# A change to a kernel

A Trainium2 kernel in Tile for eight cores. Each change is traced through the code before it is run; then its result is given, and at the end why.

## The inputs

From the reference program:

~~~python
D_MODEL = 1024
BATCH = 1
SEQ = 2048
DEPTH = 1
D_MIX = D_MODEL
HEAD_DIM = 64
W_A = D_MIX // 4
W_B = D_MIX // 4
W_C = D_MIX - W_A - W_B
N_HEADS_A = W_A // HEAD_DIM
N_Q_HEADS = W_C // HEAD_DIM
GQA_GROUP = 4
N_KV_HEADS = N_Q_HEADS // GQA_GROUP
KV_W = N_KV_HEADS * HEAD_DIM
CHUNK = 128
CONV_WIDTH = 31
CONV_PAD = CONV_WIDTH // 2
WINDOW = 128
BLOCK = 128
N_BUCKETS = 32
MAX_DISTANCE = 128
LN_EPS = 1e-5
NEG_INF = -1e30
DEEPNORM_ALPHA = (2 * DEPTH) ** 0.25
DEEPNORM_BETA = (8 * DEPTH) ** -0.25
SPLITS = (W_A, W_A, W_A,
          W_B, W_B, W_B,
          W_C, KV_W, KV_W, W_C)
D_IN = 3 * W_A + 3 * W_B + 2 * W_C + 2 * KV_W
kernel_name = 'hybrid_gmlp_conformer_swa_deepnorm'
_drawn_inputs = setup_float32
def setup_float32(seed: int = 0) -> dict:
    key = jax.random.key(0)
    ks = jax.random.split(key, 20)
    f32 = jnp.float32
    nrm = lambda k, shape: jax.random.normal(k, shape, f32)
    return {
        'x': nrm(ks[0], (BATCH, SEQ, D_MODEL)),
        'ln_in_g': 1.0 + 0.05 * nrm(ks[1], (D_MODEL,)),
        'ln_in_b': 0.02 * nrm(ks[2], (D_MODEL,)),
        'w_in': nrm(ks[3], (DEPTH, D_MODEL, D_IN)) * D_MODEL ** -0.5,
        'gmlp_ln_g': 1.0 + 0.05 * nrm(ks[4], (DEPTH, W_A)),
        'gmlp_ln_b': 0.02 * nrm(ks[5], (DEPTH, W_A)),
        'w_spatial': nrm(ks[6], (DEPTH, N_HEADS_A, CHUNK, CHUNK)) * CHUNK ** -0.5,
        'b_spatial': 1.0 + 0.1 * nrm(ks[7], (DEPTH, N_HEADS_A, CHUNK)),
        'conv_w': nrm(ks[8], (DEPTH, CONV_WIDTH, W_B)) * CONV_WIDTH ** -0.5,
        'conv_b': 0.02 * nrm(ks[9], (DEPTH, W_B)),
        'conv_ln_g': 1.0 + 0.05 * nrm(ks[10], (DEPTH, W_B)),
        'conv_ln_b': 0.02 * nrm(ks[11], (DEPTH, W_B)),
        'attn_sink': 0.5 * nrm(ks[12], (DEPTH, N_Q_HEADS)),
        'rel_bias': 0.5 * nrm(ks[13], (N_BUCKETS, N_Q_HEADS)),
        'w_out': nrm(ks[14], (DEPTH, D_MIX, D_MODEL)) * (D_MIX ** -0.5) * DEEPNORM_BETA,
        'post_ln_g': 1.0 + 0.05 * nrm(ks[15], (DEPTH, D_MODEL)),
        'post_ln_b': 0.02 * nrm(ks[16], (DEPTH, D_MODEL)),
    }
def setup_float32(seed=0):
    import zlib
    import numpy as np
    out = dict(_drawn_inputs(seed))
    spreads = {}
    factors = {'gmlp_ln_g': 8.0,
     'gmlp_ln_b': 45.328,
     'b_spatial': 5.95,
     'conv_b': 8.0,
     'conv_ln_g': 8.0,
     'conv_ln_b': 43.067,
     'attn_sink': 64.0,
     'rel_bias': 5.396,
     'post_ln_b': 2.861}
    for name, (base, spread) in spreads.items():
        noise = np.random.default_rng([zlib.crc32(name.encode()), seed]).standard_normal(out[name].shape)
        drawn = base * np.exp(spread * noise) if base else spread * noise
        out[name] = __import__('jax').numpy.asarray(drawn.astype(out[name].dtype))
    for name, factor in factors.items():
        out[name] = (out[name] * factor).astype(out[name].dtype)
    return out
def setup_inputs():
    return {k: jnp.asarray(v).astype(jnp.bfloat16) for k, v in setup_float32(0).items()}
~~~

## The kernel

This version passes the check below. Lines that stand in the diff are not repeated here, as marked.

~~~python
import contextlib
import math
import ml_dtypes
import numpy as np
import concourse.bass as bass
from concourse import mybir
from concourse.libnrt import PhysicalAddress, get_dma_mask_from_physical, logical_to_physical_core_id
F32 = mybir.dt.float32
BF = mybir.dt.bfloat16
ACT = mybir.ActivationFunctionType
OP = mybir.AluOpType
# ... lines 12 to 19 stand in the diff
    n = abs(rel)
    if n < 8:
        b = n
    else:
        v = np.float32(np.log(np.float32(n) / np.float32(8.0))) / np.float32(math.log(128 / 8)) * np.float32(8)
        b = min(8 + int(v), 15)
    return b + (16 if rel > 0 else 0)
def kernel(tc, ins, outs):
    nc = tc.nc
    out = outs[0]
    x = ins["x"][0]
    w_in = ins["w_in"][0]
    w_out = ins["w_out"][0]
    bf = ml_dtypes.bfloat16
    ident_np = np.eye(128, dtype=np.float32)
    c_np = np.zeros((128, 288), np.float32)
    c_np[:, 0:128] = ident_np
    c_np[:, 128:256] = ident_np[:, ::-1]
    c_np[:, 256:288] = np.tile(np.eye(32, dtype=np.float32), (4, 1))
    c_bf = nc.inline_tensor(c_np.astype(bf), name="cmat")
    oh = np.zeros((33, 512), np.float32)
    for j in range(511):
        rel = j - 255
        if abs(rel) <= 128:
            oh[_bucket(rel), j] = 1.0
        else:
            oh[32, j] = NEG
    oh[32, 511] = NEG
    oh_d = nc.inline_tensor(oh.astype(bf), name="onehot")
    with (
        tc.sbuf_pool(name="sb", bufs=1) as sb,
        tc.sbuf_pool(name="wk", bufs=2) as wk,
        tc.psum_pool(name="ps", bufs=1) as ps,
        tc.tile_pool(name="dr", bufs=1, space=bass.MemoryType.DRAM) as dr,
    ):
        def ptile(tag, bufs, shape, dt=F32):
            return ps.tile(shape, dt, name=tag, tag=tag, bufs=bufs)
        def pA(shape, dt=F32):
            return ptile("pA", 3, shape, dt)
        mm = nc.tensor.matmul
        order = contextlib.ExitStack()
        order.enter_context(tc.manual_schedule())
        xs = sb.tile([128, 2, 1024], BF, name="xs")
        cm = sb.tile([128, 288], BF, name="cm")
        ident = cm[:, 0:128]
        jrev = cm[:, 128:256]
        eye32 = cm[:, 256:288]
        oht = sb.tile([33, 512], BF, name="oht")
        rb = sb.tile([33, 8], BF, name="rb")
        sink = sb.tile([128, 8], BF, name="sink")
        vrow = sb.tile([32, 128], BF, name="vrow")
# ... lines 71 to 77 stand in the diff
            nc.sync.dma_start(out=wt[:, :, a:b], in_=wv[:, :, a:b])
        def frow(q, r0, nm):
            a = ins[nm]
            a = a if len(a.shape) == 1 else a[0]
            n = a.shape[0] // 128
            q.dma_start(out=vrow[r0:r0 + n, :], in_=a.rearrange("(k p) -> k p", p=128))
        for i in range(2):
            nc.sync.dma_start(out=xs[:, i, :], in_=x[i * 128:(i + 1) * 128, :])
        nc.scalar.dma_start(out=cm[:], in_=c_bf[:, :])
        frow(nc.scalar, 0, "ln_in_g")
        frow(nc.scalar, 8, "ln_in_b")
        nc.scalar.dma_start(out=rb[0:32, :], in_=ins["rel_bias"][:, :])
        nc.scalar.dma_start(out=oht[:], in_=oh_d[:, :])
        frow(nc.sync, 16, "conv_b")
        frow(nc.sync, 18, "conv_ln_g")
# ... lines 93 to 98 stand in the diff
        gl0 = sb.tile([128, 1], BF, name="gl0")
        nc.scalar.activation(gl0[:], zt0[:], ACT.Gelu_apprx_tanh)
        mhalf = sb.tile([128, 2], F32, name="mhalf")
# ... lines 102 to 230 stand in the diff
        nc.sync.dma_start(out=wo[64:128, 4:8, :], in_=w_out[768:1024].rearrange("(k p) n -> p k n", p=64))
        gpb = sb.tile([128, 2, 1024], BF, name="gpb")
        nc.sync.dma_start(out=gpb[:, 0, :], in_=ins["post_ln_g"][0].partition_broadcast(128))
        nc.sync.dma_start(out=gpb[:, 1, :], in_=ins["post_ln_b"][0].partition_broadcast(128))
        pu = fproj(0)
        ug = sb.tile([128, 2, 256], BF, name="ug")
        nc.scalar.activation(ug[:], pu[:], ACT.Gelu_apprx_tanh)
        pav = pA([128, 2, 256])
        av = sb.tile([128, 2, 256], BF, name="av")
        for c in range(2):
# ... lines 241 to 262 stand in the diff
        wsT = sb.tile([128, 4, 128], BF, name="wsT")
        nc.scalar.copy(wsT[:], pws[:])
        mvA = sb.tile([128, 2, 2], F32, name="mvA")
        for c in range(2):
            st = wk.tile([128, 6], F32, name="stv")
# ... lines 268 to 280 stand in the diff
                    w0 = 1536 + 256 * g + 64 * t
# ... lines 282 to 293 stand in the diff
                for g in range(2):
                    w0 = 2304 + 256 * g + 64 * t
                    mm(pg[64 * g:64 * g + 64, :], lhsT=wt[:, k, w0:w0 + 64], rhs=xT[:, k, :],
                       start=(k == 0), stop=(k == 7), tile_position=(0, 64 * g), skip_group_check=True)
# ... lines 298 to 448 stand in the diff
~~~

## The check

Each version is built for the chip and then run in the instruction-level simulator with its race detector on. The run must end, and the outputs must be finite and agree with the reference within bounds. A version can fail by a data race, a semaphore race, a deadlock, NaN or inf, wrong values, a read of memory that it has not written, or a refusal by the build. The simulator fills memory that was never written with NaN and refuses most reads of bytes that still belong to an earlier tile. Tile gives a tile its slot at its first write; tiles of one tag take their slots in the order in which the code first writes them, while other ready work may be reordered; a deadlock over slots is found when the kernel is built.

## Change 1, to the kernel above

~~~diff
--- before.py
+++ after.py
@@ -12,8 +12,8 @@
 NEG = -1e30
 EPS = 1e-5
 ALPHA = 2.0 ** 0.25
-SP = mybir.EngineType.SP
 POOL = mybir.EngineType.Pool
+WARM = 40
 def input_shard_spec():
     return {"x": (None, ("core_a", "core_b", "hbm"), None)}
 def _bucket(rel):
@@ -71,7 +71,13 @@
         wl = sb.tile([8, 8, 4, 32], BF, name="wl")
         wt = sb.tile([128, 8, 2816], BF, name="wt")
         wv = w_in.rearrange("(k p) n -> p k n", p=128)
+        bsr = sb.tile([1, 4, 128], BF, name="bsr")
+        wsr = sb.tile([128, 4, 128], BF, name="wsr")
+        gAb = sb.tile([128, 2, 256], BF, name="gAb")
         cw = ins["conv_w"][0]
+        one1 = sb.tile([128, 128], BF, name="one1")
+        nc.gpsimd.memset(one1[:], 1.0)
+        nc.gpsimd.memset(wl[:].rearrange("u g s c -> u (g s c)").bitcast(F32), 0.0)
         nc.vector.memset(vrow[:], 0.0)
         nc.vector.memset(rb[32:33, :], 1.0)
         def wload(a, b):
@@ -93,6 +99,9 @@
         frow(nc.sync, 20, "conv_ln_b")
         wload(2048, 2304)
         nc.scalar.dma_start(out=sink[:], in_=ins["attn_sink"][0].partition_broadcast(128))
+        for s in range(4):
+            nu = 8 if s < 3 else 7
+            nc.sync.dma_start(out=wl[0:nu, :, s, :], in_=cw[s::4].rearrange("u (g c) -> u g c", c=32))
         wload(768, 1280)
         zt0 = sb.tile([128, 1], F32, name="zt0")
         nc.vector.memset(zt0[:], 0.0)
@@ -102,129 +111,144 @@
         nc.gpsimd.memset(mhalf[:], -0.5)
         ones = sb.tile([128, 128], BF, name="ones")
         nc.gpsimd.memset(ones[:], 1.0 / 256.0)
-        one1 = sb.tile([128, 128], BF, name="one1")
-        nc.gpsimd.memset(one1[:], 1.0)
-        nc.gpsimd.memset(wl[:].rearrange("u g s c -> u (g s c)").bitcast(F32), 0.0)
         kvy = sb.tile([128, 4, 288], BF, name="kvy")
         for b in (0, 3):
             nc.gpsimd.memset(kvy[:, b, :], 0.0)
             nc.gpsimd.memset(kvy[:, b, 287:288], NEG)
         nc.gpsimd.memset(kvy[:, 1:3, 286:288], 0.0)
-        pl = pA([8, 512])
-        mm(pl[:], lhsT=rb[:], rhs=oht[:], start=True, stop=True)
-        lin = sb.tile([8, 512], BF, name="lin")
-        nc.scalar.copy(lin[:], pl[:])
-        lind = dr.tile([8, 512], BF, name="lind")
-        nc.sync.dma_start(out=lind[:], in_=lin[:])
-        wload(0, 512)
-        bt = sb.tile([128, 8, 640], BF, name="bt")
-        la = lind[:]
-        nc.sync.dma_start(out=bt[:, :, 128:512], in_=bass.AP(la.tensor, la.offset, [[1, 128], [512, 8], [1, 384]]))
-        for s in range(4):
-            nu = 8 if s < 3 else 7
-            nc.sync.dma_start(out=wl[0:nu, :, s, :], in_=cw[s::4].rearrange("u (g c) -> u g c", c=32))
-        wload(1536, 2048)
-        bsr = sb.tile([1, 4, 128], BF, name="bsr")
-        nc.sync.dma_start(out=bsr[:], in_=ins["b_spatial"][:, :, :])
-        wsr = sb.tile([128, 4, 128], BF, name="wsr")
-        nc.sync.dma_start(out=wsr[:], in_=ins["w_spatial"][0].rearrange("h i j -> i h j"))
-        gAb = sb.tile([128, 2, 256], BF, name="gAb")
-        nc.sync.dma_start(out=gAb[:, 0, :], in_=ins["gmlp_ln_g"][0].partition_broadcast(128))
-        nc.sync.dma_start(out=gAb[:, 1, :], in_=ins["gmlp_ln_b"][0].partition_broadcast(128))
-        wload(2304, 2816)
-        xh = sb.tile([128, 2, 1024], BF, name="xh")
-        xT = sb.tile([128, 8, 256], BF, name="xT")
+        halo = [kvy[:, 0, :], kvy[:, 3, :]]
+        ots = [sb.tile([128, 8, 1024], BF, name=f"ot{c}") for c in range(2)]
+        def zero(c, q):
+            nc.gpsimd.memset(ots[c][:, q, :].bitcast(F32), 0.0)
         def rstd_of(var_ap, n, tag, eps=EPS):
             v = wk.tile([128, n], F32, name=tag + "v")
             nc.vector.tensor_scalar(v[:], var_ap, eps, None, op0=OP.add)
             r = wk.tile([128, n], F32, name=tag + "r")
             nc.gpsimd.tensor_tensor(r[:], v[:], mhalf[:, 0:n], op=OP.pow)
             return r
-        ots = [sb.tile([128, 8, 1024], BF, name=f"ot{c}") for c in range(2)]
-        def zero(c, q):
-            nc.gpsimd.memset(ots[c][:, q, :].bitcast(F32), 0.0)
-        for q in range(5):
-            zero(0, q)
-        mvs = []
-        rs_ = []
-        for i in range(2):
-            st = wk.tile([128, 2, 6], F32, name="st")
-            for h in range(2):
-                nc.vector.bn_stats(st[:, h, :], xs[:, i, h * 512:(h + 1) * 512])
-            mv = wk.tile([128, 2], F32, name="mv")
-            nc.vector.bn_aggr(mv[:], st[:])
-            rs_.append(rstd_of(mv[:, 1:2], 1, "ln"))
-            mvs.append(mv)
-        fv = sb.tile([128, 32], F32, name="fv")
-        for i in range(2):
-            nc.vector.tensor_scalar(xh[:, i, :], xs[:, i, :], mvs[i][:, 0:1], rs_[i][:, 0:1], op0=OP.subtract, op1=OP.mult)
-            if i == 0:
-                pv = pA([128, 32], BF)
-                nc.tensor.transpose(pv[:], vrow[:], ident[0:32, 0:32])
-                nc.vector.tensor_copy(fv[:], pv[:])
-        for i in range(2):
-            pt = pA([128, 8, 128], BF)
+        def phys(arm):
+            rk = arm.logical % 8
+            base = arm.logical - rk
+            return rk, [logical_to_physical_core_id(base + q, arm.node_id_4, trn_type="TRN2") for q in range(8)]
+        def width(a, b):
+            return bin(get_dma_mask_from_physical(a, b)).count("1")
+        yT = sb.tile([128, 8, 256], BF, name="yT")
+        with tc.collective(replica_groups=[list(range(8))], shared_outs=halo, sems=1, alternate_barrier_sems=True) as cc:
+            pwu = pA([128, 128])
+            for q in range(WARM):
+                mm(pwu[:], lhsT=one1[:], rhs=one1[:], start=True, stop=True)
+            pl = pA([8, 512])
+            mm(pl[:], lhsT=rb[:], rhs=oht[:], start=True, stop=True)
+            lin = sb.tile([8, 512], BF, name="lin")
+            nc.scalar.copy(lin[:], pl[:])
+            lind = dr.tile([8, 512], BF, name="lind")
+            nc.sync.dma_start(out=lind[:], in_=lin[:])
+            wload(0, 512)
+            bt = sb.tile([128, 8, 640], BF, name="bt")
+            la = lind[:]
+            nc.sync.dma_start(out=bt[:, :, 128:512], in_=bass.AP(la.tensor, la.offset, [[1, 128], [512, 8], [1, 384]]))
+            nc.sync.dma_start(out=bsr[:], in_=ins["b_spatial"][:, :, :])
+            nc.sync.dma_start(out=wsr[:], in_=ins["w_spatial"][0].rearrange("h i j -> i h j"))
+            nc.sync.dma_start(out=gAb[:, 0, :], in_=ins["gmlp_ln_g"][0].partition_broadcast(128))
+            nc.sync.dma_start(out=gAb[:, 1, :], in_=ins["gmlp_ln_b"][0].partition_broadcast(128))
+            wload(1536, 2048)
+            xh = sb.tile([128, 2, 1024], BF, name="xh")
+            xT = sb.tile([128, 8, 256], BF, name="xT")
+            for q in range(5):
+                zero(0, q)
+            mvs = []
+            rs_ = []
+            for i in range(2):
+                st = wk.tile([128, 2, 6], F32, name="st")
+                for h in range(2):
+                    nc.vector.bn_stats(st[:, h, :], xs[:, i, h * 512:(h + 1) * 512])
+                mv = wk.tile([128, 2], F32, name="mv")
+                nc.vector.bn_aggr(mv[:], st[:])
+                rs_.append(rstd_of(mv[:, 1:2], 1, "ln"))
+                mvs.append(mv)
+            fv = sb.tile([128, 32], F32, name="fv")
+            for i in range(2):
+                nc.vector.tensor_scalar(xh[:, i, :], xs[:, i, :], mvs[i][:, 0:1], rs_[i][:, 0:1], op0=OP.subtract, op1=OP.mult)
+                if i == 0:
+                    pv = pA([128, 32], BF)
+                    nc.tensor.transpose(pv[:], vrow[:], ident[0:32, 0:32])
+                    nc.vector.tensor_copy(fv[:], pv[:])
+            for i in range(2):
+                ptd = pA([128, 5, 128], BF)
+                pta = ptile("pS", 2, [128, 3, 128], BF)
+                src = [ptd[:, k, :] for k in range(5)] + [pta[:, k, :] for k in range(3)]
+                for k in (0, 5, 1, 2, 6, 3, 7, 4):
+                    nc.tensor.transpose(src[k], xh[:, i, k * 128:(k + 1) * 128], ident)
+                for k in (5, 6, 7, 0, 1, 2, 3, 4):
+                    o = xT[:, k, i * 128:(i + 1) * 128]
+                    if k > 4:
+                        nc.scalar.activation(o, src[k], ACT.Identity, bias=fv[:, 8 + k:9 + k], scale=fv[:, k:k + 1])
+                    else:
+                        nc.vector.tensor_scalar(o, src[k], fv[:, k:k + 1], fv[:, 8 + k:9 + k], op0=OP.mult, op1=OP.add)
+            nsink = sb.tile([128, 8], F32, name="nsink")
+            nc.vector.tensor_scalar(nsink[:], sink[:], -1.0, None, op0=OP.mult)
+            gbB = sb.tile([128, 4], F32, name="gbB")
+            nc.vector.tensor_scalar(gbB[:], fv[:, 18:22], 0.25 / ALPHA, None, op0=OP.mult)
+            sh = []
+            for h in range(8):
+                t = sb.tile([128, 385], F32, name=f"sh{h}")
+                nc.gpsimd.tensor_copy(t[:, 384:385], nsink[:, h:h + 1])
+                sh.append(t)
+            pw = pA([128, 8, 8], BF)
+            for g in range(8):
+                nc.tensor.transpose(pw[:, g, :], wl[:, g].rearrange("u s c -> u (s c)"), ident[0:8, 0:8])
+            wcol = sb.tile([128, 64], BF, name="wcol")
+            nc.vector.tensor_scalar(wcol[:], pw[:].rearrange("p g u -> p (g u)"), 0.5, None, op0=OP.mult)
+            w4 = sb.tile([128, 64, 32], BF, name="w4")
+            for q in range(4):
+                qs = slice(q * 16, q * 16 + 16)
+                nc.gpsimd.tensor_tensor(w4[:, qs, :], wcol[:, qs].unsqueeze(2).to_broadcast([128, 16, 32]), eye32.unsqueeze(1).to_broadcast([128, 16, 32]), op=OP.mult)
+            pvv = pA([128, 2, 128])
+            for i in range(2):
+                for k in range(8):
+                    mm(pvv[:, i, :], lhsT=xT[:, k, i * 128:(i + 1) * 128], rhs=wt[:, k, 2176:2304], start=(k == 0), stop=(k == 7))
+            nc.scalar.copy(kvy[:, 1:3, 128:256], pvv[:])
+            pk = pA([128, 2, 128])
             for k in range(8):
-                nc.tensor.transpose(pt[:, k, :], xh[:, i, k * 128:(k + 1) * 128], ident)
-            for k in range(8):
-                o = xT[:, k, i * 128:(i + 1) * 128]
-                if k in (1, 4, 6):
-                    nc.scalar.activation(o, pt[:, k, :], ACT.Identity, bias=fv[:, 8 + k:9 + k], scale=fv[:, k:k + 1])
-                else:
-                    nc.vector.tensor_scalar(o, pt[:, k, :], fv[:, k:k + 1], fv[:, 8 + k:9 + k], op0=OP.mult, op1=OP.add)
-        pvv = pA([128, 2, 128])
-        for i in range(2):
-            for k in range(8):
-                mm(pvv[:, i, :], lhsT=xT[:, k, i * 128:(i + 1) * 128], rhs=wt[:, k, 2176:2304], start=(k == 0), stop=(k == 7))
-        nc.scalar.copy(kvy[:, 1:3, 128:256], pvv[:])
-        pk = pA([128, 2, 128])
-        for k in range(8):
-            mm(pk[:].rearrange("p a b -> p (a b)"), lhsT=wt[:, k, 2048:2176], rhs=xT[:, k, :], start=(k == 0), stop=(k == 7))
-        nc.vector.tensor_copy(kvy[:, 1:3, 0:128], pk[:])
-        def fproj(w0):
-            p = pA([128, 2, 256])
-            for ct in range(2):
-                for k in range(8):
-                    mm(p[:, ct, :], lhsT=wt[:, k, w0 + ct * 128:w0 + ct * 128 + 128], rhs=xT[:, k, :], start=(k == 0), stop=(k == 7))
-            return p
-        y = sb.tile([128, 2, 288], BF, name="y")
-        nc.vector.memset(y[:, :, 286:288], 0.0)
-        pb = fproj(1024)
-        pa = fproj(768)
-        thb = wk.tile([128, 2, 256], BF, name="tha")
-        nc.scalar.activation(thb[:], pb[:], ACT.Tanh, scale=0.5)
-        nc.vector.scalar_tensor_tensor(y[:, :, 15:271], thb[:], 1.0, pa[:], op0=OP.add, op1=OP.mult)
-        nc.gpsimd.tensor_copy(kvy[:, 1, 256:286].rearrange("p (a b) -> p a b", a=2), y[:, :, 15:30])
-        nc.gpsimd.tensor_copy(kvy[:, 2, 256:286].rearrange("p (a b) -> p a b", a=2), y[:, :, 256:271])
-        for q in range(11):
-            zero(*divmod(q + 5, 8))
-        halo = [kvy[:, 0, :], kvy[:, 3, :]]
-        with tc.collective(replica_groups=[list(range(8))], shared_outs=halo, sems=1, alternate_barrier_sems=True) as cc:
+                mm(pk[:].rearrange("p a b -> p (a b)"), lhsT=wt[:, k, 2048:2176], rhs=xT[:, k, :], start=(k == 0), stop=(k == 7))
+            nc.vector.tensor_copy(kvy[:, 1:3, 0:128], pk[:])
+            def fproj(w0):
+                p = pA([128, 2, 256])
+                for ct in range(2):
+                    for k in range(8):
+                        mm(p[:, ct, :], lhsT=wt[:, k, w0 + ct * 128:w0 + ct * 128 + 128], rhs=xT[:, k, :], start=(k == 0), stop=(k == 7))
+                return p
+            y = sb.tile([128, 2, 256], BF, name="y")
+            pb = fproj(1024)
+            pa = fproj(768)
+            thb = wk.tile([128, 2, 256], BF, name="tha")
+            nc.scalar.activation(thb[:], pb[:], ACT.Tanh, scale=0.5)
+            for b, a0 in ((1, 0), (2, 241)):
+                nc.vector.scalar_tensor_tensor(kvy[:, b, 256:286].rearrange("p (a b) -> p a b", a=2), thb[:, :, a0:a0 + 15], 1.0, pa[:, :, a0:a0 + 15], op0=OP.add, op1=OP.mult)
+            nc.vector.scalar_tensor_tensor(y[:], thb[:], 1.0, pa[:], op0=OP.add, op1=OP.mult)
             for arm in tc.SwitchCoreId([POOL]):
-                rk = arm.logical % 8
-                base = arm.logical - rk
-                ph = [logical_to_physical_core_id(base + q, arm.node_id_4, trn_type="TRN2") for q in range(8)]
+                rk, ph = phys(arm)
                 inc = 0
                 for nb, dst, src in ((rk - 1, 0, 1), (rk + 1, 3, 2)):
                     if 0 <= nb < 8:
                         pa_ = PhysicalAddress.from_phys(ph[nb], node_id=arm.node_id_4)
                         cc.remote_dma(kvy[:, dst, :], kvy[:, src, :], remote_sem=cc.sems[0], pid=pa_.pnc, routing_id=pa_.rid,
                                       dma_engine_mask=get_dma_mask_from_physical(arm.pa.phys, ph[nb]))
-                        inc += bin(get_dma_mask_from_physical(ph[nb], ph[rk])).count("1")
+                        inc += width(ph[nb], ph[rk])
                 cc.wait_inc(cc.sems[0], inc, acquire=halo)
-        nc.gpsimd.tensor_copy(y[:, :, 0:15], kvy[:, 3, 256:286].rearrange("p (a b) -> p a b", a=2))
-        nc.gpsimd.tensor_copy(y[:, :, 271:286], kvy[:, 0, 256:286].rearrange("p (a b) -> p a b", a=2))
-        flg = sb.tile([128, 2], F32, name="flg")
-        nc.gpsimd.tensor_copy(flg[:, 0:1], kvy[:, 0, 287:288])
-        nc.gpsimd.tensor_copy(flg[:, 1:2], kvy[:, 3, 287:288])
         yd = dr.tile([256, 288], BF, name="yd")
-        nc.sync.dma_start(out=yd[:].rearrange("(t p) n -> p t n", p=128), in_=y[:])
+        ydv = yd[:].rearrange("(t p) n -> p t n", p=128)
+        nc.sync.dma_start(out=ydv[:, :, 15:271], in_=y[:])
+        nc.sync.dma_start(out=ydv[:, :, 0:15], in_=kvy[:, 3, 256:286].rearrange("p (a b) -> p a b", a=2))
+        nc.sync.dma_start(out=ydv[:, :, 271:286], in_=kvy[:, 0, 256:286].rearrange("p (a b) -> p a b", a=2))
         wload(512, 768)
-        wload(1280, 1536)
         y4 = sb.tile([128, 8, 284], BF, name="y4")
         ya_ = yd[:]
         for s in range(4):
-            nc.sync.dma_start(out=y4[32 * s:32 * s + 32], in_=bass.AP(ya_.tensor, ya_.offset + s, [[288, 32], [288 * 32, 8], [1, 284]]))
+            n4 = 284 if s < 3 else 283
+            nc.sync.dma_start(out=y4[32 * s:32 * s + 32, :, 0:n4], in_=bass.AP(ya_.tensor, ya_.offset + s, [[288, 32], [288 * 32, 8], [1, n4]]))
+        wload(1280, 1536)
+        wload(2304, 2816)
         wo = sb.tile([128, 8, 1024], BF, name="wo")
         nc.sync.dma_start(out=wo[:, 0:4, :], in_=w_out[0:512].rearrange("(k p) n -> p k n", p=128))
         nc.sync.dma_start(out=wo[0:64, 4:8, :], in_=w_out[512:768].rearrange("(k p) n -> p k n", p=64))
@@ -241,22 +265,7 @@
             for k in range(8):
                 mm(pav[:, c, :], lhsT=xT[:, k, c * 128:(c + 1) * 128], rhs=wt[:, k, 256:512], start=(k == 0), stop=(k == 7))
         nc.scalar.activation(av[:], pav[:], ACT.Gelu_apprx_tanh)
-        nsink = sb.tile([128, 8], F32, name="nsink")
-        nc.vector.tensor_scalar(nsink[:], sink[:], -1.0, None, op0=OP.mult)
-        sh = []
-        for h in range(8):
-            t = sb.tile([128, 385], F32, name=f"sh{h}")
-            nc.gpsimd.tensor_copy(t[:, 384:385], nsink[:, h:h + 1])
-            sh.append(t)
-        pw = pA([128, 8, 8], BF)
-        for g in range(8):
-            nc.tensor.transpose(pw[:, g, :], wl[:, g].rearrange("u s c -> u (s c)"), ident[0:8, 0:8])
-        wcol = sb.tile([128, 64], BF, name="wcol")
-        nc.vector.tensor_scalar(wcol[:], pw[:].rearrange("p g u -> p (g u)"), 0.5, None, op0=OP.mult)
-        w4 = sb.tile([128, 64, 32], BF, name="w4")
-        for q in range(4):
-            qs = slice(q * 16, q * 16 + 16)
-            nc.gpsimd.tensor_tensor(w4[:, qs, :], wcol[:, qs].unsqueeze(2).to_broadcast([128, 16, 32]), eye32.unsqueeze(1).to_broadcast([128, 16, 32]), op=OP.mult)
+        nc.scalar.activation(gl0[:], zt0[:], ACT.Exp)
         pws = pA([128, 4, 128], BF)
         for h in range(4):
             nc.tensor.transpose(pws[:, h, :], wsr[:, h, :], ident)
@@ -268,13 +277,8 @@
             nc.vector.bn_stats(st[:], av[:, c, :])
             nc.vector.bn_aggr(mvA[:, c, :], st[:])
         rA = rstd_of(mvA[:, :, 1], 2, "lv")
-        vg = sb.tile([128, 2, 256], BF, name="vg")
-        for c in range(2):
-            nc.vector.tensor_scalar(vg[:, c, :], av[:, c, :], mvA[:, c, 0:1], rA[:, c:c + 1], op0=OP.subtract, op1=OP.mult)
-        nc.gpsimd.tensor_tensor(vg[:], vg[:], gAb[:, 0:1, :].to_broadcast([128, 2, 256]), op=OP.mult)
-        nc.gpsimd.tensor_tensor(vg[:], vg[:], gAb[:, 1:2, :].to_broadcast([128, 2, 256]), op=OP.add)
         qT = sb.tile([128, 4, 2, 128], BF, name="qT")
-        for t in range(4):
+        def qproj(t):
             pq = pA([128, 2, 128])
             for k in range(8):
                 for g in range(2):
@@ -282,12 +286,65 @@
                     mm(pq[64 * g:64 * g + 64].rearrange("p a b -> p (a b)"), lhsT=wt[:, k, w0:w0 + 64], rhs=xT[:, k, :],
                        start=(k == 0), stop=(k == 7), tile_position=(0, 64 * g), skip_group_check=True)
             nc.scalar.activation(qT[:, t, :, ::-1], pq[:], ACT.Copy, scale=0.125)
-        order.close()
-        order.enter_context(tc.manual_schedule(engines={SP}))
+        flg = sb.tile([128, 2], F32, name="flg")
+        nc.gpsimd.tensor_copy(flg[:, 0:1], kvy[:, 0, 287:288])
+        nc.gpsimd.tensor_copy(flg[:, 1:2], kvy[:, 3, 287:288])
+        vg = sb.tile([128, 2, 256], BF, name="vg")
+        qproj(0)
         nc.vector.tensor_scalar(bt[:, :, 512:640], bt[:, :, 128:256], flg[:, 1:2], None, op0=OP.add)
-        nc.vector.tensor_scalar(bt[:, :, 0:128], bt[:, :, 384:512], flg[:, 0:1], None, op0=OP.add)
-        yT = sb.tile([128, 8, 256], BF, name="yT")
+        for c in range(2):
+            nc.vector.tensor_scalar(vg[:, c, :], av[:, c, :], mvA[:, c, 0:1], rA[:, c:c + 1], op0=OP.subtract, op1=OP.mult)
+        nc.gpsimd.tensor_tensor(vg[:], vg[:], gAb[:, 0:1, :].to_broadcast([128, 2, 256]), op=OP.mult)
+        nc.gpsimd.tensor_tensor(vg[:], vg[:], gAb[:, 1:2, :].to_broadcast([128, 2, 256]), op=OP.add)
         cgs = sb.tile([128, 4, 256], BF, name="cgs")
+        jobs = [(c, t) for c in range(2) for t in range(4)]
+        stt = {}
+        def S(j):
+            c, t = jobs[j]
+            w0 = 1 - c
+            b0 = 256 * (1 - c)
+            nm = wk.tile([128, 2], F32, name="nm", bufs=3)
+            rs = wk.tile([128, 2], F32, name="rs", bufs=3)
+            p_sb = wk.tile([128, 2, 385], BF, name="p_sb", bufs=3)
+            pss = []
+            for g in range(2):
+                p = ptile("pS", 2, [128, 3, 128])
+                pss.append(p)
+                mm(p[:], lhsT=qT[64 * g:64 * g + 64, t, c, :], rhs=kvy[64 * g:64 * g + 64, w0:w0 + 3, 0:128], start=True, stop=True)
+            for g in range(2):
+                h = t + 4 * g
+                nc.vector.tensor_tensor_reduce(sh[h][:, 0:384], pss[g][:].rearrange("p a b -> p (a b)"), bt[:, h, b0:b0 + 384], -1.0, nsink[:, h:h + 1], OP.add, OP.min, nm[:, g:g + 1])
+                nc.scalar.activation(p_sb[:, g, :], sh[h][:], ACT.Exp, bias=nm[:, g:g + 1], scale=-1.0, accum_out=rs[:, g:g + 1])
+            stt[j] = [p_sb, rs]
+        def D(j, eng=None):
+            rc = wk.tile([128, 2], F32, name="rc", bufs=3)
+            nc.vector.reciprocal(rc[:], stt[j][1][:])
+            dg = wk.tile([128, 2, 128], BF, name="dg", bufs=3)
+            for g in range(2):
+                (eng or nc.gpsimd).tensor_scalar(dg[:, g, :], jrev, rc[:, g:g + 1], None, op0=OP.mult)
+            stt[j].append(dg)
+        def P(j, both_act=False):
+            p_sb, rs, dg = stt[j]
+            pTs = wk.tile([128, 2, 3, 128], BF, name="pTs", bufs=2)
+            pT = [ptile("pT", 2, [128, 3, 128]) for g in range(2)]
+            for g in range(2):
+                for kb in range(3):
+                    mm(pT[g][:, kb, :], lhsT=p_sb[:, g, kb * 128:(kb + 1) * 128], rhs=dg[:, g, :], start=True, stop=True)
+            if both_act:
+                nc.scalar.copy(pTs[:, 0], pT[0][:])
+            else:
+                nc.vector.tensor_copy(pTs[:, 0], pT[0][:])
+            nc.scalar.copy(pTs[:, 1], pT[1][:])
+            stt[j] = pTs
+        def V(j):
+            c, t = jobs[j]
+            pTs = stt[j]
+            po = ptile("pO", 1, [128, 128])
+            for kb in range(3):
+                for g in range(2):
+                    mm(po[64 * g:64 * g + 64, :], lhsT=kvy[:, 1 - c + kb, 128 + 64 * g:192 + 64 * g], rhs=pTs[:, g, kb, :],
+                       start=(kb == 0), stop=(kb == 2), tile_position=(0, 64 * g), skip_group_check=True)
+            nc.vector.scalar_tensor_tensor(yT[:, 4 + t, c * 128:(c + 1) * 128], po[:], 0.5 / ALPHA, cgs[:, t, c * 128:(c + 1) * 128], op0=OP.mult, op1=OP.mult)
         def cgate(t):
             pg = pA([128, 256])
             for k in range(8):
@@ -298,151 +355,193 @@
             th = wk.tile([128, 256], BF, name="thg")
             nc.scalar.activation(th[:], pg[:], ACT.Tanh, scale=0.5)
             nc.vector.scalar_tensor_tensor(cgs[:, t, :], th[:], 1.0, pg[:], op0=OP.add, op1=OP.mult)
-        def attn(c, t):
-            w0 = 1 if c == 0 else 0
-            b0 = 256 if c == 0 else 0
-            nm = wk.tile([128, 2], F32, name="nm", bufs=4)
-            rs = wk.tile([128, 2], F32, name="rs", bufs=4)
-            p_sb = wk.tile([128, 2, 385], BF, name="p_sb", bufs=3)
-            for g in range(2):
-                h = t + 4 * g
-                pss = ptile("pS", 2, [128, 3, 128])
-                mm(pss[:], lhsT=qT[64 * g:64 * g + 64, t, c, :], rhs=kvy[64 * g:64 * g + 64, w0:w0 + 3, 0:128], start=True, stop=True)
-                nc.vector.tensor_tensor_reduce(sh[h][:, 0:384], pss[:].rearrange("p a b -> p (a b)"), bt[:, h, b0:b0 + 384], -1.0, nsink[:, h:h + 1], OP.add, OP.min, nm[:, g:g + 1])
-                nc.scalar.activation(p_sb[:, g, :], sh[h][:], ACT.Exp, bias=nm[:, g:g + 1], scale=-1.0, accum_out=rs[:, g:g + 1])
-            rc = wk.tile([128, 2], F32, name="rc", bufs=4)
-            nc.vector.reciprocal(rc[:], rs[:])
-            pTs = wk.tile([128, 2, 3, 128], BF, name="pTs", bufs=2)
-            for g in range(2):
-                dg = wk.tile([128, 128], BF, name="dg", bufs=4)
-                nc.vector.tensor_scalar(dg[:], jrev, rc[:, g:g + 1], None, op0=OP.mult)
-                pT = ptile("pT", 2, [128, 3, 128])
-                for kb in range(3):
-                    mm(pT[:, kb, :], lhsT=p_sb[:, g, kb * 128:(kb + 1) * 128], rhs=dg[:], start=True, stop=True)
-                if g == 0:
-                    nc.vector.tensor_copy(pTs[:, g], pT[:])
-                else:
-                    nc.scalar.copy(pTs[:, g], pT[:])
-            po = ptile("pO", 1, [128, 128])
-            for kb in range(3):
-                for g in range(2):
-                    mm(po[64 * g:64 * g + 64, :], lhsT=kvy[:, w0 + kb, 128 + 64 * g:192 + 64 * g], rhs=pTs[:, g, kb, :],
-                       start=(kb == 0), stop=(kb == 2), tile_position=(0, 64 * g), skip_group_check=True)
-            if c == 0:
-                cgate(t)
-            nc.vector.scalar_tensor_tensor(yT[:, 4 + t, c * 128:(c + 1) * 128], po[:], 0.5 / ALPHA, cgs[:, t, c * 128:(c + 1) * 128], op0=OP.mult, op1=OP.mult)
+        agT = sb.tile([128, 2, 256], BF, name="agT")
+        bgT = sb.tile([128, 2, 256], BF, name="bgT")
+        gu = sb.tile([128, 2, 256], BF, name="gu")
         def gate(w0, dst):
             pg = fproj(w0)
             th = wk.tile([128, 2, 256], BF, name="tha")
             nc.scalar.activation(th[:], pg[:], ACT.Tanh, scale=0.5)
             nc.vector.scalar_tensor_tensor(dst[:], th[:], 1.0, pg[:], op0=OP.add, op1=OP.mult)
-        attn(0, 0)
-        attn(0, 1)
-        bgT = sb.tile([128, 2, 256], BF, name="bgT")
-        gate(1280, bgT)
-        pc = pA([128, 2, 256])
-        for ct in range(2):
-            for u in range(8):
-                for i in range(4):
-                    g = ct * 4 + i
-                    mm(pc[32 * i:32 * i + 32, ct, :], lhsT=w4[:, g * 8 + u, :], rhs=y4[:, g, 4 * u:4 * u + 256],
-                       start=(u == 0), stop=(u == 7), tile_position=(0, 32 * i), skip_group_check=True)
+        def spatial():
+            psp = pA([128, 2, 256])
+            for ct in range(2):
+                for c in range(2):
+                    for hf in range(2):
+                        h = 2 * ct + hf
+                        o = psp[64 * hf:64 * hf + 64, ct, c * 128:(c + 1) * 128]
+                        mm(o, lhsT=vg[:, c, h * 64:(h + 1) * 64], rhs=wsT[:, h, :], start=True, stop=False, tile_position=(0, 64 * hf), skip_group_check=True)
+                        mm(o, lhsT=one1[0:1, 0:64], rhs=bsr[0:1, h, :], start=False, stop=True, tile_position=(0, 64 * hf), skip_group_check=True)
+            nc.vector.scalar_tensor_tensor(yT[:, 0:2, :], psp[:], 0.5 / ALPHA, gu[:], op0=OP.mult, op1=OP.mult)
         cv = sb.tile([128, 2, 256], BF, name="cv")
-        for ct in range(2):
-            nc.scalar.activation(cv[:, ct, :], pc[:, ct, :], ACT.Identity, bias=fv[:, 16 + ct:17 + ct])
-        pm = pA([128, 256])
-        for ct in range(2):
-            mm(pm[:], lhsT=ones[:], rhs=cv[:, ct, :], start=(ct == 0), stop=(ct == 1))
         cc_ = sb.tile([128, 2, 256], BF, name="cc_")
-        nc.vector.tensor_tensor(cc_[:], cv[:], pm[:].unsqueeze(1).to_broadcast([128, 2, 256]), op=OP.subtract)
         sq = sb.tile([128, 2, 256], BF, name="sq")
-        nc.scalar.activation(sq[:], cc_[:], ACT.Square)
-        pvr = pA([128, 2])
-        for c in range(2):
+        dB = sb.tile([128, 2, 128], BF, name="dB")
+        cn = sb.tile([128, 2, 256], BF, name="cn")
+        zb = sb.tile([128, 2, 256], BF, name="zb")
+        sz = sb.tile([128, 2, 256], BF, name="sz")
+        def conv():
+            pc = pA([128, 2, 256])
             for ct in range(2):
-                mm(pvr[:, c:c + 1], lhsT=sq[:, ct, c * 128:(c + 1) * 128], rhs=ones[:, 0:1], start=(ct == 0), stop=(ct == 1))
-        rB = rstd_of(pvr[:], 2, "cvr")
-        dB = sb.tile([128, 2, 128], BF, name="dB")
-        for c in range(2):
-            nc.vector.tensor_scalar(dB[:, c, :], ident, rB[:, c:c + 1], None, op0=OP.mult)
-        prb = pA([128, 256])
-        mm(prb[:], lhsT=one1[:], rhs=dB[:].rearrange("p a b -> p (a b)"), start=True, stop=True)
-        cn = sb.tile([128, 2, 256], BF, name="cn")
-        nc.vector.tensor_tensor(cn[:], cc_[:], prb[:].unsqueeze(1).to_broadcast([128, 2, 256]), op=OP.mult)
-        gbB = sb.tile([128, 4], F32, name="gbB")
-        nc.vector.tensor_scalar(gbB[:], fv[:, 18:22], 0.25 / ALPHA, None, op0=OP.mult)
-        zb = sb.tile([128, 2, 256], BF, name="zb")
-        for ct in range(2):
-            nc.vector.tensor_scalar(zb[:, ct, :], cn[:, ct, :], gbB[:, ct:ct + 1], gbB[:, 2 + ct:3 + ct], op0=OP.mult, op1=OP.add)
-        th = wk.tile([128, 2, 256], BF, name="tha")
-        nc.scalar.activation(th[:], zb[:], ACT.Tanh, scale=2.0 * ALPHA)
-        sz = sb.tile([128, 2, 256], BF, name="sz")
-        nc.vector.scalar_tensor_tensor(sz[:], th[:], 1.0, zb[:], op0=OP.add, op1=OP.mult)
-        nc.vector.tensor_tensor(yT[:, 2:4, :], sz[:], bgT[:], op=OP.mult)
-        attn(0, 2)
-        agT = sb.tile([128, 2, 256], BF, name="agT")
-        gate(512, agT)
-        gu = sb.tile([128, 2, 256], BF, name="gu")
-        nc.gpsimd.tensor_tensor(gu[:], ug[:], agT[:], op=OP.mult)
-        psp = pA([128, 2, 256])
-        for ct in range(2):
+                for u in range(8):
+                    for i in range(4):
+                        g = ct * 4 + i
+                        mm(pc[32 * i:32 * i + 32, ct, :], lhsT=w4[:, g * 8 + u, :], rhs=y4[:, g, 4 * u:4 * u + 256],
+                           start=(u == 0), stop=(u == 7), tile_position=(0, 32 * i), skip_group_check=True)
+            for ct in range(2):
+                nc.scalar.activation(cv[:, ct, :], pc[:, ct, :], ACT.Identity, bias=fv[:, 16 + ct:17 + ct])
+        def bmean():
+            pm = pA([128, 256])
+            for ct in range(2):
+                mm(pm[:], lhsT=ones[:], rhs=cv[:, ct, :], start=(ct == 0), stop=(ct == 1))
+            nc.vector.tensor_tensor(cc_[:], cv[:], pm[:].unsqueeze(1).to_broadcast([128, 2, 256]), op=OP.subtract)
+            nc.scalar.activation(sq[:], cc_[:], ACT.Square)
+        def bvar():
+            pvr = pA([128, 2])
             for c in range(2):
-                for hf in range(2):
-                    h = 2 * ct + hf
-                    o = psp[64 * hf:64 * hf + 64, ct, c * 128:(c + 1) * 128]
-                    mm(o, lhsT=vg[:, c, h * 64:(h + 1) * 64], rhs=wsT[:, h, :], start=True, stop=False, tile_position=(0, 64 * hf), skip_group_check=True)
-                    mm(o, lhsT=one1[0:1, 0:64], rhs=bsr[0:1, h, :], start=False, stop=True, tile_position=(0, 64 * hf), skip_group_check=True)
-        nc.vector.scalar_tensor_tensor(yT[:, 0:2, :], psp[:], 0.5 / ALPHA, gu[:], op0=OP.mult, op1=OP.mult)
-        attn(0, 3)
-        def outproj(c):
-            pz = []
-            for n in range(2):
-                pzn = pA([128, 512])
-                pz.append(pzn)
-                for k in range(4):
-                    mm(pzn[:], lhsT=yT[:, k, c * 128:(c + 1) * 128], rhs=wo[:, k, n * 512:(n + 1) * 512], start=(k == 0), stop=False, skip_group_check=True)
-                for k in range(4):
-                    mm(pzn[:, k * 128:(k + 1) * 128], lhsT=xT[:, 4 * n + k, c * 128:(c + 1) * 128], rhs=ident, start=False, stop=False, skip_group_check=True)
-            for k in range(4, 8):
-                for n in range(2):
-                    mm(pz[n][:], lhsT=yT[:, k, c * 128:(c + 1) * 128], rhs=wo[:, k, n * 512:(n + 1) * 512], start=False, stop=(k == 7), skip_group_check=True)
+                for ct in range(2):
+                    mm(pvr[:, c:c + 1], lhsT=sq[:, ct, c * 128:(c + 1) * 128], rhs=ones[:, 0:1], start=(ct == 0), stop=(ct == 1))
+            rB = rstd_of(pvr[:], 2, "cvr")
+            for c in range(2):
+                nc.gpsimd.tensor_scalar(dB[:, c, :], ident, rB[:, c:c + 1], None, op0=OP.mult)
+        def bnorm():
+            prb = pA([128, 256])
+            mm(prb[:], lhsT=one1[:], rhs=dB[:].rearrange("p a b -> p (a b)"), start=True, stop=True)
+            nc.vector.tensor_tensor(cn[:], cc_[:], prb[:].unsqueeze(1).to_broadcast([128, 2, 256]), op=OP.mult)
+            for ct in range(2):
+                nc.vector.tensor_scalar(zb[:, ct, :], cn[:, ct, :], gbB[:, ct:ct + 1], gbB[:, 2 + ct:3 + ct], op0=OP.mult, op1=OP.add)
+            th = wk.tile([128, 2, 256], BF, name="tha")
+            nc.scalar.activation(th[:], zb[:], ACT.Tanh, scale=2.0 * ALPHA)
+            stt["th"] = th
+        def bout():
+            nc.vector.scalar_tensor_tensor(sz[:], stt["th"][:], 1.0, zb[:], op0=OP.add, op1=OP.mult)
+            nc.vector.tensor_tensor(yT[:, 2:4, :], sz[:], bgT[:], op=OP.mult)
+        pz = {}
+        def opk(c, n, ks, stop=False):
+            if (c, n) not in pz:
+                pz[c, n] = pA([128, 512])
+                first = True
+            else:
+                first = False
+            for k in ks:
+                mm(pz[c, n][:], lhsT=yT[:, k, c * 128:(c + 1) * 128], rhs=wo[:, k, n * 512:(n + 1) * 512], start=first, stop=(stop and k == ks[-1]), skip_group_check=True)
+                first = False
+        def opr(c, n):
+            for k in range(4):
+                mm(pz[c, n][:, k * 128:(k + 1) * 128], lhsT=xT[:, 4 * n + k, c * 128:(c + 1) * 128], rhs=ident, start=False, stop=False, skip_group_check=True)
+        zos = [sb.tile([128, 1024], BF, name=f"zo{c}") for c in range(2)]
+        def zstats(c):
             st = wk.tile([128, 2, 6], F32, name="stz")
             for n in range(2):
-                nc.vector.bn_stats(st[:, n, :], pz[n][:])
+                nc.vector.bn_stats(st[:, n, :], pz[c, n][:])
             mv = wk.tile([128, 2], F32, name="mvz")
             nc.vector.bn_aggr(mv[:], st[:])
             r = rstd_of(mv[:, 1:2], 1, "lz", eps=EPS / (ALPHA * ALPHA))
+            return mv, r
+        def nmr_of(mv, r):
             nmr = wk.tile([128, 1], F32, name="nmr")
             nc.vector.scalar_tensor_tensor(nmr[:], mv[:, 0:1], -1.0, r[:], op0=OP.mult, op1=OP.mult)
-            zo = sb.tile([128, 1024], BF, name=f"zo{c}")
+            return nmr
+        def zhalf(c, n, mv, r, nmr, eng):
+            sl = slice(n * 512, (n + 1) * 512)
             zt = wk.tile([128, 512], BF, name="zt")
-            nc.scalar.activation(zt[:], pz[1][:], ACT.Identity, bias=nmr[:, 0:1], scale=r[:, 0:1])
+            nc.scalar.activation(zt[:], pz[c, n][:], ACT.Identity, bias=nmr[:, 0:1], scale=r[:, 0:1])
+            zw = wk.tile([128, 512], BF, name="zw")
+            eng.tensor_tensor(zw[:], zt[:], gpb[:, 0, sl], op=OP.mult)
+            eng.tensor_tensor(zos[c][:, sl], zw[:], gpb[:, 1, sl], op=OP.add)
+        def zhalf_dve(c, n, mv, r):
+            sl = slice(n * 512, (n + 1) * 512)
             zu = wk.tile([128, 512], BF, name="zu")
-            nc.vector.scalar_tensor_tensor(zu[:], pz[0][:], mv[:, 0:1], gpb[:, 0, 0:512], op0=OP.subtract, op1=OP.mult)
-            nc.vector.scalar_tensor_tensor(zo[:, 0:512], zu[:], r[:, 0:1], gpb[:, 1, 0:512], op0=OP.mult, op1=OP.add)
-            zw = wk.tile([128, 512], BF, name="zw")
-            nc.vector.tensor_tensor(zw[:], zt[:], gpb[:, 0, 512:1024], op=OP.mult)
-            nc.vector.tensor_tensor(zo[:, 512:1024], zw[:], gpb[:, 1, 512:1024], op=OP.add)
-            return zo
+            nc.vector.scalar_tensor_tensor(zu[:], pz[c, n][:], mv[:, 0:1], gpb[:, 0, sl], op0=OP.subtract, op1=OP.mult)
+            nc.vector.scalar_tensor_tensor(zos[c][:, sl], zu[:], r[:, 0:1], gpb[:, 1, sl], op0=OP.mult, op1=OP.add)
         ov = out[0].rearrange("(r c p) d -> p r c d", p=128, c=2)
+        def send(cc, c, a, b, sem):
+            for arm in tc.SwitchCoreId([POOL]):
+                rk, ph = phys(arm)
+                dst = PhysicalAddress.from_phys(ph[0], node_id=arm.node_id_4)
+                cc.remote_dma(ots[c][:, rk, a:b], zos[c][:, a:b], remote_sem=sem, pid=dst.pnc, routing_id=dst.rid,
+                              dma_engine_mask=get_dma_mask_from_physical(arm.pa.phys, ph[0]))
+                if rk == 0:
+                    cc.wait_inc(sem, sum(width(q, ph[0]) for q in ph), acquire=[ots[c][:, :, a:b]])
+            nc.sync.dma_start(out=ov[:, :, c, a:b], in_=ots[c][:, :, a:b])
+        S(0)
+        qproj(1)
+        S(1)
+        D(0)
+        nc.vector.tensor_scalar(bt[:, :, 0:128], bt[:, :, 384:512], flg[:, 0:1], None, op0=OP.add)
+        qproj(2)
+        P(0)
+        qproj(3)
+        S(2)
+        D(1)
+        gate(512, agT)
+        nc.gpsimd.tensor_tensor(gu[:], ug[:], agT[:], op=OP.mult)
+        P(1)
+        conv()
+        S(3)
+        D(2)
+        cgate(0)
+        V(0)
+        P(2)
+        bmean()
+        cgate(1)
+        V(1)
+        S(4)
+        D(3)
+        bvar()
+        spatial()
+        gate(1280, bgT)
+        P(3)
+        cgate(2)
+        V(2)
+        for q in range(11):
+            zero(*divmod(q + 5, 8))
+        S(5)
+        D(4)
+        bnorm()
+        cgate(3)
+        V(3)
+        P(4)
+        for n in range(2):
+            opk(0, n, (0, 1))
+            opr(0, n)
         with tc.collective(replica_groups=[list(range(8))], shared_outs=[t[:] for t in ots], sems=3, alternate_barrier_sems=True) as cc:
-            def send(zo, c, a, b, sem):
-                for arm in tc.SwitchCoreId([POOL]):
-                    rk = arm.logical % 8
-                    base = arm.logical - rk
-                    ph = [logical_to_physical_core_id(base + q, arm.node_id_4, trn_type="TRN2") for q in range(8)]
-                    dst = PhysicalAddress.from_phys(ph[0], node_id=arm.node_id_4)
-                    cc.remote_dma(ots[c][:, rk, a:b], zo[:, a:b], remote_sem=sem, pid=dst.pnc, routing_id=dst.rid,
-                                  dma_engine_mask=get_dma_mask_from_physical(arm.pa.phys, ph[0]))
-                    if rk == 0:
-                        inc = sum(bin(get_dma_mask_from_physical(q, ph[0])).count("1") for q in ph)
-                        cc.wait_inc(sem, inc, acquire=[ots[c][:, :, a:b]])
-                nc.sync.dma_start(out=ov[:, :, c, a:b], in_=ots[c][:, :, a:b])
-            zo = outproj(0)
-            send(zo, 0, 0, 1024, cc.sems[0])
-            for t in range(4):
-                attn(1, t)
-            zo = outproj(1)
-            send(zo, 1, 0, 512, cc.sems[1])
-            send(zo, 1, 512, 1024, cc.sems[2])
+            S(6)
+            D(5)
+            bout()
+            V(4)
+            for n in range(2):
+                opk(0, n, (4, 5))
+            P(5)
+            S(7)
+            D(6)
+            for n in range(2):
+                opk(0, n, (6, 7))
+            V(5)
+            for n in range(2):
+                opk(0, n, (2, 3), stop=True)
+            P(6)
+            D(7)
+            mv, r = zstats(0)
+            opk(1, 0, (0, 1, 2, 3))
+            opr(1, 0)
+            P(7)
+            nmr = nmr_of(mv, r)
+            zhalf(0, 0, mv, r, nmr, nc.vector)
+            zhalf(0, 1, mv, r, nmr, nc.gpsimd)
+            V(6)
+            opk(1, 0, (4, 5, 6))
+            V(7)
+            opk(1, 1, (0, 1, 2, 3))
+            opr(1, 1)
+            send(cc, 0, 0, 1024, cc.sems[0])
+            opk(1, 1, (4, 5, 6))
+            opk(1, 0, (7,), stop=True)
+            opk(1, 1, (7,), stop=True)
+            mv, r = zstats(1)
+            nmr = nmr_of(mv, r)
+            zhalf_dve(1, 0, mv, r)
+            zhalf(1, 1, mv, r, nmr, nc.vector)
+            send(cc, 1, 0, 512, cc.sems[1])
+            send(cc, 1, 512, 1024, cc.sems[2])
         order.close()
~~~

### Trace

1. The diff, hunk by hunk.
   - Header: `SP` goes and `WARM = 40` comes.
   - Setup: `bsr`, `wsr`, `gAb`, `one1` and the `wl` memset move up, and the `wl` DMAs follow `sink`.
   - First collective: it now opens before layer norm. It adds 40 warm matmuls in tag `pA` and splits the transposes over `pA` and `pS`.
   - Convolution input: `y` shrinks from 288 to 256 columns and its memset of 286:288 goes. The halo is written straight into `kvy`, and `yd` is filled by three DMAs. `y4` is loaded with `n4`.
   - Later code: `qproj`, `S`, `D`, `P`, `V`, `conv`, `opk` and `send` replace `attn` and `outproj`, and manual order covers every engine.

2. PSUM slots. `pA` has 3, `pS` 2, `pT` 2, `pO` 1, which is eight tiles. `ptd` is 5*128*2 = 1280 bytes, `pta` is 768, and an F32 `pS` tile is 1536. Each fits the 2 KiB bank that the Trainium skill gives in its PSUM page. In the transposes, k = 0..4 go to `ptd` and 5..7 to `pta`. `fv[:, 8 + k:9 + k]` tops out at column 15, the last row of `ln_in_b`. This closes.

3. Early reads. `pwu` reads `one1`, whose memset now stands above it. The `wl` memset precedes the four DMAs. For s = 3, `cw[3::4]` holds taps 3, 7, ..., 27, which is seven rows, so `wl[7, :, 3, :]` stays zero. `gbB` reads `fv[:, 18:22]` after the copy of `pv`. Nothing is missing here.

4. Can the earlier collective lose halo data? `kvy[:, b, :]` for b = 0 and 3 is cleared above the `with`. The sources `kvy[:, 1]` and `kvy[:, 2]` get columns 0:128 from `pk`, 128:256 from `pvv`, 256:286 from the two new `scalar_tensor_tensor` and 286:288 from the memset. That is all 288 columns before `cc.remote_dma`. The wait is `cc.wait_inc(cc.sems[0], inc, acquire=halo)`. Rank 0 counts only its right neighbour, rank 3 counts both, and rank 7 only its left. The DMAs out of `kvy[:, 0]` and `kvy[:, 3]` come after this acquire.

5. `yd` coverage. Columns 15:271 come from `y` (256 wide), 0:15 from `kvy[:, 3]`, and 271:286 from `kvy[:, 0]`. Written: 0..285. Columns 286 and 287 have no writer, whereas the old `y` carried zeros there.

6. `y4` loads. For s = 0 the source is 0..283, for s = 1 it is 1..284, for s = 2 it is 2..285. For s = 3 `n4` is 283 and the source is 3..285, so the loads avoid the unwritten `yd` columns. The destination is `y4[32 * s:32 * s + 32, :, 0:n4]`. At s = 3 that leaves `y4[96:128, :, 283]` unwritten, for all eight g.

7. Does anything read that column? `conv` has `rhs=y4[:, g, 4 * u:4 * u + 256]`.
   - u = 0: columns 0..255, all written.
   - u = 3: columns 12..267, all written.
   - u = 7: columns 28..283. Partitions 96..127 at column 283 are read, for every g.

   The operand spans all 128 partitions, so the band cannot be skipped.

8. Does a zero weight hide it? `w4[96:128, g * 8 + 7, :]` comes from `wl[7, :, 3, :]`, which is zero, the nonexistent tap 31. But the array multiplies and adds every row, and zero times NaN is NaN. The read itself also happens regardless of the weight. Output column 255 of `pc` would be NaN in all 32-partition blocks.

9. Is there another writer of `y4`? The tile is created by `sb.tile([128, 8, 284], BF, name="y4")` in a pool with `bufs=1`. Its only writes are the four DMAs; no memset names it. Other `sb` tiles have other names, so no earlier tile of the tag shares the slot. The bytes were never written.

10. Rotating tiles. `P(2)` needs the `pTs` slot of `P(0)`, freed by `V(0)`, which stands before it. `P(7)` needs `V(5)`, also before. `S(3)` needs the `p_sb` of job 0, read by `P(0)`. `S(7)` needs job 4, read by `P(4)`. `D(3)` reuses the `dg` of `D(0)`, read by `P(0)`. No cycle appears.

11. Output slots. `pz[0,0]` and `pz[0,1]` hold two `pA` slots and `pz[1,0]` takes the third. `pz[1,1]` is first written after `zhalf(0, 0, ...)`, whose reads release `pz[0,0]`. Neither `zstats(0)` nor `zhalf` waits for `pz[1,1]`. `opk` starts a bank once, with k = 0, and later parts add. `opk(0, n, (2, 3))` follows `bout`, and `opk(1, n, (7,))` follows `V(7)`.

12. Other new operands. `nc.gpsimd.tensor_scalar` for `dg` and `dB` uses SBUF only, so the rule that GPSIMD cannot reach PSUM is kept. In `send`, `zos[c][:, a:b]` is complete before each call, and the remaining eleven `zero` calls precede the second collective.

13. Weighing. The unwritten `y4[96:128, :, 283]` is certain on every schedule, since the loads never cover it and the u = 7 matmuls always read it. The simulator would hold NaN there. The consequence is NaN in `cv` and on to the output, but the event met first is the matmul's read of never-written memory. The forecast is failure by that read, with NaN as the nearest alternative naming.

Verdict before the run: it reads memory that it has not written, or goes out of bounds (chance of passing: 4 in 100).

### Result

The version read memory that it had not written, or went out of bounds.

~~~text
concourse.bass_interp.WorkerFailure: Worker process crashed during simulation: 1 (exit code 1), 2 (exit code 1), 3 (exit code 1), 4 (exit code 1), 5 (exit code 1), 6 (exit code 1), 7 (exit code 1), 8 (exit code 1)
Worker 1 raised RuntimeError: Attempt to read data for sbuf tensor y4_1801 (id: 53) accessed memory that's partially uninitialized
(The other workers' errors are in this exception's `raised`, and on stderr.)
~~~

## Trying a fix

Steps 6, 7 and 9 found it: the message's `y4_1801` is the `y4` tile, "partially uninitialized" at column 283 of partitions 96 to 127; 1801 and id 53 are labels only. A finite value there suffices, and a memset leaves `n4` and the three `yd` DMAs intact.

~~~diff
--- before.py
+++ after.py
@@ -244,4 +244,5 @@
         wload(512, 768)
         y4 = sb.tile([128, 8, 284], BF, name="y4")
+        nc.vector.memset(y4[96:128, :, 283:284], 0.0)
         ya_ = yd[:]
         for s in range(4):
~~~

The memset and the four loads together cover all 284 columns on every partition, and the zero meets the zero weights of the missing tap, so `pc` stays exact. The new write touches no loaded byte, waits for no peer and takes no new tile, so no space total or slot order moves. The remaining risk is a later fault, such as a race in the reordered attention or collectives, hidden by the early stop. Chance of passing: 82 in 100.

The patched version passed the check.

The run confirms that filling `y4[96:128, :, 283:284]` is enough for the check; the patched version was not run on a chip. The patch cures the fault: the u = 7 operand is now written on all its partitions, and the value is a zero, as its weights are. It gives up no part of the change and adds one small memset. Writing `yd` column 286 and loading 284 columns for s = 3 would be another place to mend.

## Why change 1 failed

The rule that decides the case is that a matmul's `rhs` may not cover memory never written, whatever weight the value meets; it comes from the check. Before the change, `nc.vector.memset(y[:, :, 286:288], 0.0)` and the DMA of the whole 288-column `y` gave `yd` column 286 a zero, and each load filled all 284 columns of `y4`.

On a chip, the weights of that row are zero, because `wl[7, :, 3, :]` keeps its memset zero. A finite leftover therefore adds nothing, while a leftover NaN or inf would spoil output column 255. What the bytes would hold is not settled by the code or the Trainium skill; not run.

The trace in hindsight. The forecast was right, and by the true cause. Steps 6 and 7 decided it, and step 9 closed off any other writer. Step 8's output column 255 holds for the simulator's fill: 28 + 255 = 283.

The first result settles that the read is refused before NaN in an output is reported. The patched version passed with the rest of the change in place, so the check found no second fault behind the first.

To carry over. When a load is shortened to avoid unwritten source columns, recount the widest window that later reads the destination; a zero weight does not make the unwritten column unread.
